# A change to a kernel

A Trainium2 kernel in Tile for eight cores. Each change is traced through the code before it is run; then its result is given, and at the end why.

## The inputs

From the reference program:

~~~python
D_MODEL = 1024
BATCH = 1
SEQ = 512
DEPTH = 2
HEAD_DIM = 64
NSA_HEADS = 8
NSA_GROUPS = 2
NSA_HPG = NSA_HEADS // NSA_GROUPS
CMP_LEN = 32
CMP_STRIDE = 16
CMP_HIDDEN = 256
SEL_BLK = 64
N_SEL = 16
WINDOW = 512
DSA_HEADS = 8
DSA_KV_RANK = 128
IDX_HEADS = 8
IDX_DIM = 64
DSA_TOPK = 256
DIFF_HEADS = 8
DIFF_DIM = 64
D_FF = 4 * D_MODEL
NUM_BUCKETS = 32
MAX_DISTANCE = 128
REL_HEADS = NSA_HEADS + DSA_HEADS
QBLK = 128
N_EVEN = (DEPTH + 1) // 2
N_ODD = DEPTH // 2
ALPHA = (2 * DEPTH) ** 0.25
BETA = (8 * DEPTH) ** -0.25
NEG_INF = -1e30
BIG = 1e9
EPS = 1e-5
NSA_Q = NSA_HEADS * HEAD_DIM
NSA_KV = 2 * NSA_GROUPS * HEAD_DIM
NSA_GATE = NSA_HEADS * 3
DSA_Q = DSA_HEADS * HEAD_DIM
EVEN_SIZES = (NSA_Q, NSA_KV, NSA_KV, NSA_KV, NSA_GATE, DSA_Q, DSA_KV_RANK, IDX_HEADS * IDX_DIM, IDX_DIM, IDX_HEADS)
EVEN_IN = sum(EVEN_SIZES)
EVEN_OUT = NSA_Q + DSA_HEADS * HEAD_DIM
ODD_IN = 3 * DIFF_HEADS * 2 * DIFF_DIM
ODD_OUT = DIFF_HEADS * 2 * DIFF_DIM
~~~

The reference program's inputs, by name, type and shape, before any split over the cores:

~~~text
x: bfloat16 [1, 512, 1024]
c: bfloat16 [1, 1024]
rel_bias: bfloat16 [32, 16]
ada_w: bfloat16 [2, 1024, 6144]
ada_b: bfloat16 [2, 6144]
ln_g: bfloat16 [2, 2, 1024]
ln_b: bfloat16 [2, 2, 1024]
ev_w_in: bfloat16 [1, 1024, 2528]
ev_w_out: bfloat16 [1, 1024, 1024]
nsa_pe_k: bfloat16 [1, 32, 64]
nsa_pe_v: bfloat16 [1, 32, 64]
nsa_w1_k: bfloat16 [1, 2048, 256]
nsa_w2_k: bfloat16 [1, 256, 64]
nsa_w1_v: bfloat16 [1, 2048, 256]
nsa_w2_v: bfloat16 [1, 256, 64]
dsa_kv_norm: bfloat16 [1, 128]
dsa_w_uk: bfloat16 [1, 128, 8, 64]
dsa_w_uv: bfloat16 [1, 128, 8, 64]
od_w_in: bfloat16 [1, 1024, 3072]
od_w_out: bfloat16 [1, 1024, 1024]
diff_lam: bfloat16 [1, 4, 64]
diff_subln: bfloat16 [1, 128]
mlp_w1: bfloat16 [2, 1024, 4096]
mlp_w2: bfloat16 [2, 4096, 1024]
~~~

## The kernel

This version passes the check below. Parts that the changes do not touch are left out, as marked.

~~~python
import math
import numpy as np
import ml_dtypes
import concourse.bass as bass
from concourse import mybir
BF = mybir.dt.bfloat16
F32 = mybir.dt.float32
ALU = mybir.AluOpType
ACTF = mybir.ActivationFunctionType
AX = mybir.AxisListType
G8 = [list(range(8))]
ALL = ("core_a", "core_b", "hbm")
NEG = -1e30
EPS = 1e-5
# ... lines 15 to 30 left out
def _consts():
# ... lines 32 to 67 left out
    ident = np.eye(128, dtype=np.float32)
    pk = np.concatenate([ident[::-1], esel.reshape(128, 512)], axis=1)
    f1 = np.concatenate([stack, hmask.reshape(128, 24)], axis=1)
    f2 = np.concatenate([kst, esel[:64].reshape(64, 512)], axis=1)
    return dict(E=E.astype(bf), Er=Er.astype(bf), ident=ident.astype(bf), pk=pk.astype(bf), f1=f1, f2=f2.astype(np.float32),
                cmask=cmask.astype(bf))
def kernel(tc, ins, outs):
    nc = tc.nc
    V, A, P, T, S = nc.vector, nc.scalar, nc.gpsimd, nc.tensor, nc.sync
    C = {k: nc.inline_tensor(np.ascontiguousarray(v), name="cst_" + k) for k, v in _consts().items()}
    pid = S.partition_id()
    def bound(v, hi):
        return nc.s_assert_within(v, 0, hi, skip_runtime_bounds_check_because="a function of the core index, which is below 8")
    g_of = bound(pid >> 2, 1)
    with tc.sbuf_pool(name="sb", bufs=1) as sb, tc.sbuf_pool(name="wk", bufs=2) as wk, \
            tc.psum_pool(name="mm", bufs=4) as pmm, tc.psum_pool(name="pt", bufs=2) as ppt, \
            tc.psum_pool(name="po", bufs=2) as ppo, tc.tile_pool(name="dr", bufs=1, space=bass.MemoryType.DRAM) as dr:
        def mmt(shape=(128, 512), dt=F32):
            return pmm.tile(list(shape), dt, tag="mm", name="mmt")
        def ptt(shape=(128, 512), dt=F32):
            return ppt.tile(list(shape), dt, tag="pt", name="ptt")
        def pot(shape=(128, 512), dt=F32):
            return ppo.tile(list(shape), dt, tag="po", name="pot")
        SHARE = {}
        for tag, names in {
            "s0": "ysb ysd", "s1": "wiq yrb yrd", "s2": "w1ck wd", "s3": "w1cv", "s4": "w1_0 w1_1", "s5": "adaw1 w2_0 w2_1",
            "he": "hT hea heb hec", "hd": "adaw0 hdb hdd", "e0": "jk hof za zb zc zd", "e1": "wq da db dc dd", "e2": "wkv nna nnb nnc nnd",
            "e3": "xo xna xnb xnc xnd", "e4": "wik qd", "e5": "ike fo", "e6": "sqa sqb sqc sqd sqk", "e7": "hoa hob hoc hod kvs", "e8": "qs rsk", "e9": "hd2h vdT", "ea": "hd2l vd", "eb": "qr frl", "ec": "zqa zqb zqc zqd", "ed": "xha xhc", "ee": "xla xlc frs", "ef": "meana meanb meanc meand", "eg": "rstda rstdb rstdc rstdd",
        }.items():
            for n in names.split():
                SHARE[n] = (tag, 1)
        for n in "adaw2 wo0 wo1 fe".split():
            SHARE[n] = ("wo", 2)
        for n in "abcd":
            SHARE["af" + n + "x"] = ("af", 2)
        def st(name, shape, dt=BF):
            if name in SHARE:
                tag, b = SHARE[name]
                return wk.tile(list(shape), dt, tag=tag, bufs=b, name=name)
            return sb.tile(list(shape), dt, name=name)
        def load(name, shape, src, dt=BF, eng=None):
            t = st(name, shape, dt)
            (eng or S).dma_start(out=t[:], in_=src)
            return t
        def rsq(y, ps, w, mul=None):
            n = y.shape[1]
            v = wk.tile([128, n], F32, tag=f"rv{w}", bufs=2, name="rv")
            t = wk.tile([128, n], F32, tag=f"rt{w}", bufs=2, name="rt")
            if mul is None:
                V.tensor_scalar(out=v[:], in0=ps, scalar1=EPS, scalar2=None, op0=ALU.add)
            else:
                V.tensor_scalar(out=v[:], in0=ps, scalar1=mul, scalar2=EPS, op0=ALU.mult, op1=ALU.add)
            yi = y.bitcast(mybir.dt.int32)
            V.tensor_scalar(out=yi, in0=v[:].bitcast(mybir.dt.int32), scalar1=1, scalar2=None, op0=ALU.logical_shift_right)
            V.tensor_scalar(out=yi, in0=yi, scalar1=-1, scalar2=0x5F3759DF, op0=ALU.mult, op1=ALU.add)
            for _ in range(2):
                V.tensor_tensor(out=t[:], in0=y, in1=y, op=ALU.mult)
                V.scalar_tensor_tensor(out=t[:], in0=t[:], scalar=-0.5, in1=v[:], op0=ALU.mult, op1=ALU.mult)
                V.scalar_tensor_tensor(out=y, in0=t[:], scalar=1.5, in1=y, op0=ALU.add, op1=ALU.mult)
        def ag(o, i, stream=None):
            with tc.collective(replica_groups=G8, shared_outs=[o], sems=1, stream=stream) as cc:
                inc = cc.remote_dma_broadcast_einops(o, i, remote_sem=cc.sems[0], repeat="R p f -> S p R f")
                return cc.wait_inc(cc.sems[0], inc, acquire=[o])
        def a2a(o, i, stream=None):
            with tc.collective(replica_groups=G8, shared_outs=[o], sems=1, stream=stream) as cc:
                inc = cc.remote_dma_broadcast_einops(o, i, remote_sem=cc.sems[0], rearrange="R p S f -> S p R f")
                return cc.wait_inc(cc.sems[0], inc, acquire=[o])
        win = ins["ev_w_in"][0]
        x = ins["x"][0]
        EV = [None]
        def after(t, e):
            tc.add_manual_dep(t.ins, e.ins.name, mybir.DependencyInfo(mybir.DependencyClass.NoSync, mybir.DependencyReason.SCHED_ONLY), reason="issue order")
            return t
        def gload(out, src):
            t = S.dma_start(out=out, in_=src)
            if EV[0] is not None:
                tc.add_manual_dep(t.ins, EV[0].ins.name, mybir.DependencyInfo(mybir.DependencyClass.Sync, mybir.DependencyReason.DATA), reason="load order")
            return t
        dmy = st("dmy", [128, 1], F32)
        P.memset(dmy[:], 1.0)
        A.activation(out=dmy[:], in_=dmy[:], func=ACTF.Exp)
        cT = load("cT", [128, 1], ins["c"][0].rearrange("(p o) -> p o", o=1), eng=A)
        adaw0 = load("adaw0", [128, 2048], ins["ada_w"][0, :, 0:2048])
        xo = st("xo", [64, 1024])
        for i in range(4):
            S.dma_start(out=xo[16 * i:16 * i + 16, :], in_=x[bass.ds(pid * 16 + 128 * i, 16), :])
        ident = load("ident", [128, 128], C["ident"][:, :], eng=A)
        abr = load("abr", [96, 128], ins["ada_b"][:, :].flatten().rearrange("(k p) -> k p", p=128), eng=A)
        wik = st("wik", [128, 8, 128])
        S.dma_start(out=wik[:, :, 0:64], in_=win[:, 2456:2520].rearrange("(c p) f -> p c f", p=128))
        P.tensor_copy(out=wik[:, :, 64:128], in_=wik[:, :, 0:64])
        tabA = st("tabA", [33, 16])
        P.memset(tabA[:], NEG)
        S.dma_start(out=tabA[0:32, :], in_=ins["rel_bias"][:, :])
        Ert = load("Ert", [33, 528], C["Er"][bass.ds(pid, 1)].rearrange("o b y -> (o b) y"))
        onesb = st("onesb", [128, 128])
        P.memset(onesb[:], 1.0 / 1024)
        onesr = st("onesr", [128, 128])
        P.memset(onesr[:], 1.0 / 128)
        def gl(name, shape, src, dt=BF):
# ... lines 168 to 173 stand in the diff
        V.tensor_scalar(out=cf[:, 1:2], in0=cf[:, 1:2], scalar1=1.0, scalar2=None, op0=ALU.add)
        V.reciprocal(out=cf[:, 1:2], in_=cf[:, 1:2])
        V.tensor_tensor(out=cf[:, 2:3], in0=cf[:, 1:2], in1=cT[:], op=ALU.mult)
        ch = st("ch", [128, 2])
        V.tensor_copy(out=ch[:, 0:1], in_=cf[:, 2:3])
        V.tensor_tensor(out=ch[:, 1:2], in0=cf[:, 2:3], in1=ch[:, 0:1], op=ALU.subtract)
        def tr(out_ps, in_, rows):
            return T.transpose(out_ps, in_, ident[0:rows, 0:rows])
        pa = mmt((128, 96), BF)
        tr(pa[:, :], abr[:, :], 96)
        adab = st("adab", [128, 96], F32)
        A.copy(out=adab[:], in_=pa[:])
        for l in range(2):
            for k in (1, 4):
                o = 48 * l + 8 * k
                P.tensor_scalar(out=adab[:, o:o + 8], in0=adab[:, o:o + 8], scalar1=1.0, scalar2=None, op0=ALU.add)
        ada = st("ada", [128, 96], F32)
        ADM = []
        def ada_part(w, k0, n, nm, order=None):
            pp = mmt((128, n, 2))
            for k in range(n):
                t = T.matmul(pp[:, k, :], lhsT=w[:, 128 * k:128 * k + 128], rhs=ch[:], start=True, stop=True)
                if order is not None and k == 0:
                    after(t, order[0])
            mine = st("adam" + nm, [128, n], F32)
            t = V.tensor_reduce(out=mine[:], in_=pp[:], axis=AX.X, op=ALU.add)
            if order is not None and order[1] is not None:
                after(t, order[1])
            ev = st("adae" + nm, [128, 8, n], F32)
            ADM.append(t)
            w_ = ag(ev[:], mine[:], "s")
            V.tensor_reduce(out=ada[:, k0:k0 + n], in_=ev[:].rearrange("p r k -> p k r"), axis=AX.X, op=ALU.add)
            return V.tensor_tensor(out=ada[:, k0:k0 + n], in0=ada[:, k0:k0 + n], in1=adab[:, k0:k0 + n], op=ALU.add)
        ada_part(adaw0, 0, 16, "a")
        EV[0] = ADM[0]
# ... lines 209 to 213 left out
        po = mmt((128, 8, 64), BF)
        for c in range(8):
            tr(po[:, c, :], xo[:, 128 * c:128 * c + 128], 64)
        xres = st("xres", [128, 8, 64], F32)
        A.copy(out=xres[:], in_=po[:])
        def bc64(v):
            return v.unsqueeze(2).to_broadcast([128, v.shape[1], 64])
# ... lines 221 to 236 left out
        V.tensor_copy(out=iks[:, 0, :], in_=pik[:])
        EV[0] = V.tensor_tensor(out=iks[:, 1, :], in0=pik[:], in1=iks[:, 0, :], op=ALU.subtract)
# ... lines 239 to 244 left out
        for o, w in ((0, 512), (512, 16)):
            pf = mmt((16, w))
# ... lines 247 to 249 left out
        A.dma_start(out=frd[:], in_=frs[:])
# ... lines 251 to 254 left out
        P.tensor_copy(out=knf[:], in_=knorm[:])
# ... lines 256 to 268 left out
        BTl = st("BTl", [128, 2, 512])
# ... lines 270 to 272 left out
        per = st("per", [32, 128])
# ... lines 274 to 277 left out
        for nm in ("k", "v"):
# ... lines 279 to 282 left out
        for hp in range(4):
            pq = mmt((128, 64))
# ... lines 285 to 304 left out
        for hp in range(4):
# ... lines 306 to 309 left out
            rl = wk.tile([128, 512], F32, tag="rl", name="rl")
# ... lines 311 to 317 left out
        ps_i = ppo.tile([64, 512], F32, tag="po", name="psi")
        psi_mm = T.matmul(ps_i[:], lhsT=stack, rhs=acc[:], start=True, stop=True)
        work = st("work", [64, 512], F32)
        V.tensor_tensor(out=work[:], in0=ps_i[:], in1=cm[:], op=ALU.add)
# ... lines 322 to 326 left out
        V.tensor_reduce(out=bs[:, 0:1], in_=ps_i[:], axis=AX.X, op=ALU.max)
        V.tensor_reduce(out=bs[:, 1:2], in_=ps_i[:], axis=AX.X, op=ALU.min)
        V.tensor_tensor(out=bs[:, 2:3], in0=bs[:, 0:1], in1=bs[:, 1:2], op=ALU.subtract)
        V.tensor_scalar(out=dl[:], in0=kst, scalar1=bs[:, 2:3], scalar2=None, op0=ALU.mult)
        V.tensor_tensor(out=bs[:, 3:4], in0=bs[:, 1:2], in1=dl[:, 0:1], op=ALU.add)
        V.scalar_tensor_tensor(out=bs[:, 4:5], in0=dl[:, 0:1], scalar=-2.0, in1=bs[:, 1:2], op0=ALU.mult, op1=ALU.subtract)
# ... lines 333 to 347 left out
        V.tensor_tensor(out=bs[:, 6:7], in0=bs[:, 1:2], in1=dl[:, 16:17], op=ALU.add)
        V.tensor_scalar(out=jk[:], in0=work[:], scalar1=bs[:, 6:7], scalar2=0.0, op0=ALU.is_ge, op1=ALU.add, accum_out=bs[:, 7:8])
        V.scalar_tensor_tensor(out=jk[:], in0=jk[:], scalar=-1e38, in1=work[:], op0=ALU.mult, op1=ALU.add)
        V.tensor_scalar(out=bs[:, 8:9], in0=bs[:, 7:8], scalar1=-1.0, scalar2=127.0, op0=ALU.mult, op1=ALU.add)
        V.tensor_scalar(out=bs[:, 8:9], in0=bs[:, 8:9], scalar1=7.0, scalar2=None, op0=ALU.min)
        m8 = st("m8", [64, 8], F32)
        V.max(out=m8[:], in_=jk[:])
        m8b = st("m8b", [64, 8], F32)
        V.scalar_tensor_tensor(out=m8b[:], in0=kst[:, 17:25], scalar=bs[:, 8:9], in1=m8[:], op0=ALU.is_equal, op1=ALU.mult, accum_out=bs[:, 9:10])
        M = st("M", [128, 512])
# ... lines 358 to 360 left out
        pk = mmt()
# ... lines 362 to 365 left out
        A.copy(out=kvs[:].rearrange("p (i r j) -> p i r j", i=4, r=8), in_=pk[:].rearrange("p (r i j) -> p i r j", r=8, i=4))
        kv = st("kv", [128, 8, 512])
        EV[0] = ag(kv[:], kvs[:], "b")
        pq = mmt()
# ... lines 370 to 374 left out
        A.copy(out=wukT[:], in_=pw[:])
        qt = st("qt", [128, 512])
        A.mul(out=qt[:], in_=pq[:], mul=0.125)
        P.tensor_copy(out=qs[:, :, 0, :], in_=qt[:].rearrange("p (s f) -> p s f", s=8))
        pl = mmt()
        T.matmul(pl[:], lhsT=wukT[:], rhs=qt[:], start=True, stop=True)
        A.copy(out=qs[:, :, 1, :], in_=pl[:].rearrange("p (s f) -> p s f", s=8))
# ... lines 382 to 393 left out
        flip, esel = pk_[:, 0:128], pk_[:, 128:640].rearrange("p (i m) -> p i m", i=4)
# ... lines 395 to 405 left out
        wo0 = st("wo0", [128, 8, 1024])
# ... lines 407 to 410 left out
        w1 = [None, None]
        w2 = [None, None]
# ... lines 413 to 417 left out
        for u in (3, 5):
            pv = ptt((128, 512), BF)
            for b in range(4):
                tr(pv[:, 128 * b:128 * b + 128], kv[:, u, 128 * b:128 * b + 128], 128)
            vt[u] = st(f"vt{u}", [128, 4, 128])
            after(SG[3 if u == 3 else 4], A.copy(out=vt[u][:].rearrange("p b f -> p (b f)"), in_=pv[:]))
        qbd = st("qbd", [128, 4, 8, 16])
        P.memset(qbd[:], 0.0)
        for g in range(2):
            r = slice(64 * g, 64 * g + 64)
            P.tensor_copy(out=qbd[r, :, 4 * g:4 * g + 4, :], in_=qr[r, 4 * g:4 * g + 4, 0:64].rearrange("p h (i j) -> p i h j", i=4))
        qlb = st("qlb", [128, 4, 8, 16])
        P.tensor_copy(out=qlb[:], in_=qr[:, :, 64:128].rearrange("p h (i j) -> p i h j", i=4))
        pgg = mmt((64, 24))
        n = 0
        for hx in (hoh, hol):
            for c in range(8):
                t = T.matmul(pgg[:], lhsT=hx[:, c, :], rhs=wgi[:, c, 0:24], start=(n == 0), stop=(n == 15))
                if n == 0:
                    after(t, psi_mm)
                n += 1
        gi = st("gi", [64, 24], F32)
        A.copy(out=gi[:], in_=pgg[:])
        pge = mmt((128, 4, 24))
        for i in range(4):
            T.matmul(pge[:, i, :], lhsT=eself[:, i, :], rhs=gi[:], start=True, stop=True)
        gm = st("gm", [128, 4, 24], F32)
        for i in range(4):
            V.tensor_tensor(out=gm[:, i, :], in0=pge[:, i, :], in1=hmask, op=ALU.mult)
        gate = st("gate", [128, 4, 3], F32)
        V.tensor_reduce(out=gate[:], in_=gm[:].rearrange("p i (h b) -> p i b h", b=3), axis=AX.X, op=ALU.add)
        V.tensor_scalar(out=gate[:], in0=gate[:], scalar1=-1.0, scalar2=80.0, op0=ALU.mult, op1=ALU.min)
        after(A.activation(out=gate[:], in_=gate[:], func=ACTF.Exp), SG[3])
        V.tensor_scalar(out=gate[:], in0=gate[:], scalar1=1.0, scalar2=None, op0=ALU.add)
        V.reciprocal(out=gate[:], in_=gate[:])
        vld = st("vld", [128, 1], F32)
        P.tensor_scalar(out=vld[:], in0=BTn[:, 415:416], scalar1=-1e29, scalar2=None, op0=ALU.is_gt)
        V.tensor_tensor(out=gate[:, 0, 0:1], in0=gate[:, 0, 0:1], in1=vld[:], op=ALU.mult)
        perT = mmt((128, 32), BF)
        tr(perT[:], per[:], 32)
        ph = mmt((64, 3, 31))
        for u in range(2):
            after(SG[3], A.copy(out=ksh[:, u, 2, 0:32:2], in_=perT[:, 16 * u:16 * u + 16]))
            for c in range(16):
                T.matmul(ph[32 * u:32 * u + 32], lhsT=w1c[u][:, c, :], rhs=ksh[:, u, :, 2 * c:2 * c + 481:16], start=(c == 0), stop=(c == 15))
        uu = st("uu", [64, 3, 62], F32)
        A.copy(out=uu[:, 2, 0:1], in_=ph[:, 2, 0:1])
        A.activation(out=uu[:, 0, :], in_=ph[:, 0:2, :].rearrange("p g n -> p (g n)"), func=ACTF.Identity, bias=uu[:, 2, 0:1], scale=1.0)
        P.tensor_tensor(out=uu[:, 1, :], in0=uu[:, 0, :], in1=uu[:, 0, :], op=ALU.mult)
# ... lines 467 to 472 stand in the diff
        hde = st("hde", [64, 8, 62])
        EV[0] = ag(hde[:], hid[:], "s")
        adaw2 = gl("adaw2", [128, 6144], ins["ada_w"][1, :, :])
        wd = st("wd", [128, 8, 3, 128])
        for k in range(3):
            gload(wd[:, :, k, :], ins["od_w_in"][0][:, bass.ds(pid * 128 + 1024 * k, 128)].rearrange("(c p) f -> p c f", p=128))
        kraw = kv[:, 6, :]
        sqk = st("sqk", [128, 512])
        P.tensor_tensor(out=sqk[:], in0=kraw, in1=kraw, op=ALU.mult)
        pss = mmt((128, 4))
        for b in range(4):
            T.matmul(pss[:, b:b + 1], lhsT=sqk[:, 128 * b:128 * b + 128], rhs=onesr[:, 0:1], start=True, stop=True)
        rs = st("rsk", [128, 4], F32)
        rsq(rs[:], pss[:], "k")
        kg = st("kg", [128, 128])
        P.tensor_scalar(out=kg[:], in0=ident[:], scalar1=knf[:], scalar2=None, op0=ALU.mult)
        pck = mmt((128, 4, 128))
        for b in range(4):
            T.matmul(pck[:, b, :], lhsT=kraw[:, 128 * b:128 * b + 128], rhs=kg[:], start=True, stop=True)
        ck = st("ck", [128, 4, 128])
        V.tensor_tensor(out=ck[:], in0=pck[:], in1=rs[:].unsqueeze(2).to_broadcast([128, 4, 128]), op=ALU.mult)
        pv = mmt((128, 512), BF)
        for b in range(4):
            tr(pv[:, 128 * b:128 * b + 128], ck[:, b, :], 128)
# ... lines 497 to 508 stand in the diff
                T.matmul(j[:], lhsT=ident[:], rhs=rhs, start=True, stop=True)
        def attn(mms, W, gsc, eng):
            ps = mmt((128, W))
            for n, (l, r) in enumerate(mms):
                T.matmul(ps[:], lhsT=l, rhs=r, start=(n == 0), stop=(n == len(mms) - 1))
            nm = wk.tile([128, 4], F32, tag="nm", bufs=6, name="nm")
            V.tensor_reduce(out=nm[:, 0:1], in_=ps[:], axis=AX.X, op=ALU.max, negate=True)
            pe = wk.tile([128, 512], BF, tag="pe", bufs=8, name="pe")
            LX[0] = A.activation(out=pe[:, 0:W], in_=ps[:], func=ACTF.Exp, bias=nm[:, 0:1], scale=1.0, accum_out=nm[:, 1:2])
            dg = wk.tile([128, 128], BF, tag="dg", bufs=12, name="dg")
            V.reciprocal(out=nm[:, 2:3], in_=nm[:, 1:2])
            if gsc is None:
                eng.tensor_scalar(out=dg[:], in0=ident[:], scalar1=nm[:, 2:3], scalar2=None, op0=ALU.mult)
            else:
                eng.tensor_scalar(out=dg[:], in0=ident[:], scalar1=gsc, scalar2=nm[:, 2:3], op0=ALU.mult, op1=ALU.mult)
            return pe, dg
        TL = [None]
        def transp(pairs, nb, eng):
            pt = ptt((128, nb, 128))
            for b in range(nb):
                for n, (pe, dg) in enumerate(pairs):
                    TL[0] = T.matmul(pt[:, b, :], lhsT=pe[:, 128 * b:128 * b + 128], rhs=dg[:], start=(n == 0), stop=(n == len(pairs) - 1))
            pT = wk.tile([128, 4, 128], BF, tag="pT", bufs=6, name="pT")
            if eng is A:
                A.copy(out=pT[:, 0:nb, :], in_=pt[:])
            else:
                V.tensor_copy(out=pT[:, 0:nb, :], in_=pt[:])
            return pT
        oT = st("oT", [128, 8, 4, 16])
        osw = st("osw", [128, 4, 4, 16], F32)
        PVL = [None]
        def nsa_sw(i):
            W = 128 * (i + 1)
# ... lines 542 to 544 left out
            for bi, (uk, uvv) in enumerate(((2, 3), (4, 5))):
                pe, dg = attn([(ql, kv[:, uk, 0:W]), (ident[:], BTn[:, u0:512])], W, gate[:, i, bi + 1:bi + 2], P)
                pT_ = transp([(pe, dg)], i + 1, A if bi else V)
                ptl.append((pT_, vt[uvv], TL[0]))
            PVL[0] = ptl[1][2]
            o = pot((128, 128))
            seq = [(v[:, b, :], pT[:, b, :]) for pT, v, _ in ptl for b in range(i + 1)]
            for n, (l, r) in enumerate(seq):
                T.matmul(o[:], lhsT=l, rhs=r, start=(n == 0), stop=(n == len(seq) - 1))
            for g in range(2):
                r = slice(64 * g, 64 * g + 64)
                A.copy(out=osw[r, :, i, :], in_=o[r, 64 * g:64 * g + 64].rearrange("p (h j) -> p h j", h=4))
        pec = st("pec", [128, 4, 128])
        P.memset(pec[:], 0.0)
        def nsa_cmp():
# ... lines 560 to 572 left out
            for i in range(4):
                dg = wk.tile([128, 128], BF, tag="dg", bufs=12, name="dg")
                (P if i % 2 else V).tensor_scalar(out=dg[:], in0=ident[:], scalar1=gate[:, i, 0:1], scalar2=nmc[:, i, 2:3], op0=ALU.mult, op1=ALU.mult)
                T.matmul(ptc[:, i, :], lhsT=pec[:, i, :], rhs=dg[:], start=True, stop=True)
            pT = wk.tile([128, 4, 128], BF, tag="pT", bufs=6, name="pT")
# ... lines 578 to 596 left out
        A.mul(out=kcT[:], in_=pkc[:], mul=0.5)
# ... lines 598 to 603 left out
        A.mul(out=vc[0:31, :].rearrange("p (g d) -> p g d", g=2), in_=pvc[:], mul=0.5)
        lp = st("lp", [128, 2, 64], F32)
        P.tensor_tensor(out=lp[:], in0=lamr[:, 0:4:2, :], in1=lamr[:, 1:4:2, :], op=ALU.mult)
        le = st("le", [128, 4], F32)
        V.tensor_reduce(out=le[:, 0:2], in_=lp[:], axis=AX.X, op=ALU.add)
        A.activation(out=le[:, 2:4], in_=le[:, 0:2], func=ACTF.Exp)
        nlam = st("nlam", [128, 1], F32)
        P.tensor_tensor(out=nlam[:], in0=le[:, 3:4], in1=le[:, 2:3], op=ALU.subtract)
        P.tensor_scalar(out=nlam[:], in0=nlam[:], scalar1=LAM_INIT, scalar2=None, op0=ALU.subtract)
        sbl = st("sbl", [128, 1], F32)
        P.tensor_scalar(out=sbl[:], in0=subl[:], scalar1=1.0 - LAM_INIT, scalar2=None, op0=ALU.mult)
        frl = st("frl", [2, 640])
        for o, w in ((0, 512), (512, 128)):
            pf = mmt((2, w))
# ... lines 618 to 620 left out
        S.dma_start(out=fld[:], in_=frl[:])
# ... lines 622 to 627 left out
        A.copy(out=lnT[:], in_=pln[:])
        lnA = st("lnA", [128, 64], F32)
        A.mul(out=lnA[:], in_=pln[:], mul=ALPHA)
# ... lines 631 to 634 left out
        def lng(l, k):
            return lnT[:, 16 * l + 8 * k:16 * l + 8 * k + 8]
        def lga(l, k):
            return lnA[:, 16 * l + 8 * k:16 * l + 8 * k + 8]
        def lba(l, k):
            return lnA[:, 32 + 16 * l + 8 * k:32 + 16 * l + 8 * k + 8]
        def lnb(l, k):
            return lnT[:, 32 + 16 * l + 8 * k:32 + 16 * l + 8 * k + 8]
        def bcc(v):
            return v.unsqueeze(1).to_broadcast([128, 8, 64])
        def plus1(name, v):
            t = st(name, [128, 8], F32)
            P.tensor_scalar(out=t[:], in0=v, scalar1=1.0, scalar2=None, op0=ALU.add)
            return t
        def hvec(name, l, k, sh, sc):
            gg = st(name + "g", [128, 8], F32)
            bb = st(name + "b", [128, 8], F32)
            P.tensor_tensor(out=gg[:], in0=lng(l, k), in1=sc, op=ALU.mult)
            P.tensor_tensor(out=bb[:], in0=lnb(l, k), in1=sc, op=ALU.mult)
            P.tensor_tensor(out=bb[:], in0=bb[:], in1=sh, op=ALU.add)
            return gg, bb
        g1a = plus1("g1a", adac(0, 2))
        g2a = plus1("g2a", adac(0, 5))
        hv1 = hvec("hv1", 0, 0, adac(0, 3), adac(0, 4))
        xra = st("xra", [128, 8, 64], F32)
        P.tensor_scalar(out=xra[:], in0=xres[:], scalar1=ALPHA, scalar2=None, op0=ALU.mult)
        ar = ada_part(adaw2, 48, 48, "c", (TL[0], None))
        olT = st("olT", [128, 8, 4, 16])
        for i in range(4):
            W = 128 * (i + 1)
            ql = qlb[:, i].rearrange("p h j -> p (h j)")
            pe, dg = attn([(ql, ckT[:, 0:W]), (ident[:], BTd[:, 384 - 128 * i:512]), (esel[:, i, :], M[:, 0:W])][:3 if i else 2], W, None, V)
            pT = transp([(pe, dg)], i + 1, A)
            o = pot((128, 128))
            for b in range(i + 1):
                T.matmul(o[:], lhsT=ck[:, b, :], rhs=pT[:, b, :], start=(b == 0), stop=(b == i))
            V.tensor_copy(out=olT[:, :, i, :], in_=o[:].rearrange("p (h j) -> p h j", h=8))
        pov = mmt((128, 4, 64))
        for h in range(8):
            g = h // 4
            T.matmul(pov[64 * g:64 * g + 64, h % 4, :], lhsT=wuv[:, h, :], rhs=olT[:, h].rearrange("p i j -> p (i j)"), start=True, stop=True)
# ... lines 676 to 859 stand in the diff
~~~

## The check

Each version is built for the chip and then run in the instruction-level simulator with its race detector on. The run must end, and the outputs must be finite and agree with the reference within bounds. A version can fail by a data race, a semaphore race, a deadlock, NaN or inf, wrong values, a read of memory that it has not written, or a refusal by the build. The simulator fills memory that was never written with NaN and refuses most reads of bytes that still belong to an earlier tile. Tile gives a tile its slot at its first write; tiles of one tag take their slots in the order in which the code first writes them, while other ready work may be reordered; a deadlock over slots is found when the kernel is built.

## Change 1, to the kernel above

~~~diff
--- before.py
+++ after.py
@@ -168,6 +168,8 @@
             t = st(name, shape, dt)
             gload(t[:], src)
             return t
+        epsb = st("epsb", [128, 1], F32)
+        P.memset(epsb[:], EPS)
         cf = st("cf", [128, 4], F32)
         V.tensor_scalar(out=cf[:, 0:1], in0=cT[:], scalar1=-1.0, scalar2=80.0, op0=ALU.mult, op1=ALU.min)
         A.activation(out=cf[:, 1:2], in_=cf[:, 0:1], func=ACTF.Exp)
@@ -467,6 +469,9 @@
         P.tensor_scalar(out=uu[:, 1, :], in0=uu[:, 1, :], scalar1=0.044715, scalar2=1.0, op0=ALU.mult, op1=ALU.add)
         P.tensor_tensor(out=uu[:, 1, :], in0=uu[:, 1, :], in1=uu[:, 0, :], op=ALU.mult)
         A.activation(out=uu[:, 1, :], in_=uu[:, 1, :], func=ACTF.Tanh, scale=0.7978845608028654)
+        lnx = st("lnx", [128, 1], F32)
+        A.activation(out=lnx[0:64, :], in_=uu[:, 1, 0:1], func=ACTF.Square)
+        A.activation(out=lnx[0:64, :], in_=lnx[0:64, :], func=ACTF.Ln, bias=epsb[0:64, :])
         hid = st("hid", [64, 62])
         P.tensor_scalar(out=uu[:, 1, :], in0=uu[:, 1, :], scalar1=1.0, scalar2=None, op0=ALU.add)
         P.tensor_tensor(out=hid[:], in0=uu[:, 1, :], in1=uu[:, 0, :], op=ALU.mult)
@@ -497,12 +502,6 @@
         ckT = st("ckT", [128, 512])
         A.copy(out=ckT[:], in_=pv[:])
         LX = [None]
-        tch = st("tch", [128, 2], F32)
-        P.memset(tch[:], 1.0)
-        epsb = st("epsb", [128, 1], F32)
-        P.memset(epsb[:], EPS)
-        def table(func, dep):
-            return after(A.activation(out=tch[:, 0:1], in_=tch[:, 1:2], func=func), dep)
         def warm(rhs, n):
             j = ptt((128, rhs.shape[1]))
             for _ in range(n):
@@ -676,184 +675,259 @@
         V.tensor_copy(out=oT[:, 4:8].rearrange("p c i j -> p c (i j)"), in_=pov[:])
         def flt(t):
             return t.rearrange("p c f -> p (c f)")
-        HV = (slice(0, 4), slice(4, 8))
-        def bch(v):
-            return v.unsqueeze(1).to_broadcast([128, 4, 64])
-        SQ = [None]
-        def norm(zs, zq, nm):
-            pm = mmt((128, 2, 64))
-            for c in range(8):
-                T.matmul(pm[:], lhsT=onesb[:], rhs=zq[:, :, c, :], start=(c == 0), stop=(c == 7))
-            warm(flt(zq[:, 0]), 6)
-            mean = st("mean" + nm, [128, 64], F32)
-            A.copy(out=mean[:], in_=pm[:, 0, :])
-            var = st("var", [128, 64], F32)
-            sd = st("sd", [128, 64], F32)
-            V.scalar_tensor_tensor(out=var[:], in0=mean[:], scalar=-1.0, in1=mean[:], op0=ALU.mult, op1=ALU.mult)
-            V.tensor_tensor(out=var[:], in0=var[:], in1=pm[:, 1, :], op=ALU.add)
-            V.tensor_scalar(out=var[:], in0=var[:], scalar1=0.0, scalar2=None, op0=ALU.max)
-            SQ[0] = A.activation(out=sd[:], in_=var[:], func=ACTF.Sqrt, bias=epsb[:], scale=1.0)
-            d = st("d" + nm, [128, 8, 64], F32)
-            rstd = st("rstd" + nm, [128, 64], F32)
-            V.tensor_tensor(out=d[:, HV[0]], in0=zs[0], in1=bch(mean[:]), op=ALU.subtract)
-            V.reciprocal(out=rstd[:], in_=sd[:])
-            return d, rstd, mean
-        def affine(zz, nm, gg, bb, out, done):
-            d, rstd, mean = norm(zz[0], zz[1], nm)
-            nn = st("nn" + nm, [128, 8, 64], F32)
-            t = None
-            for h in range(2):
-                q = HV[h]
-                if h:
-                    after(V.tensor_tensor(out=d[:, q], in0=zz[0][1], in1=bch(mean[:]), op=ALU.subtract), t)
-                V.tensor_tensor(out=nn[:, q], in0=d[:, q], in1=bch(rstd[:]), op=ALU.mult)
-                for c in range(4 * h, 4 * h + 4):
-                    if c % 4 < 2:
-                        t = V.tensor_scalar(out=out[:, c, :], in0=nn[:, c, :], scalar1=gg[:, c:c + 1], scalar2=bb[:, c:c + 1], op0=ALU.mult, op1=ALU.add)
-                    else:
-                        A.activation(out=out[:, c, :], in_=nn[:, c, :], func=ACTF.Identity, scale=gg[:, c:c + 1], bias=bb[:, c:c + 1])
-                done(h)
-            return nn
-        def post(zz, l, k, gg, bb, nm):
-            ho = st("ho" + nm, [128, 8, 64])
-            he = st("he" + nm, [128, 2, 8, 256])
-            def done(h):
-                EV[0] = ag(he[:, h], flt(ho[:, HV[h]]))
-            nn = affine(zz, nm, gg, bb, ho, done)
-            warm(flt(ho[:]), 7)
-            xn = st("xn" + nm, [128, 8, 64], F32)
-            tx = st("af" + nm + "x", [128, 8, 64], F32)
-            P.tensor_tensor(out=tx[:], in0=nn[:], in1=bc64(lga(l, k)), op=ALU.mult)
-            P.tensor_tensor(out=xn[:], in0=tx[:], in1=bc64(lba(l, k)), op=ALU.add)
-            return xn, [he[:, c // 4].rearrange("p r (c f) -> p r c f", c=4)[:, :, c % 4, :] for c in range(8)]
-        def outproj(wo, oTv, g1, xr, nm):
-            z = st("z" + nm, [128, 8, 64], F32)
-            zq = st("zq" + nm, [128, 2, 8, 64])
-            for hf in range(2):
-                q = HV[hf]
-                pp = mmt((128, 4, 64))
-                for co in range(4):
+        def bcf(v):
+            return v.unsqueeze(2).to_broadcast([128, 8, 32])
+        def bct(v):
+            return v.unsqueeze(1).to_broadcast([128, 8, 32])
+        def syn(t, e):
+            tc.add_manual_dep(t.ins, e.ins.name, mybir.DependencyInfo(mybir.DependencyClass.Sync, mybir.DependencyReason.DATA), reason="issue order")
+            return t
+        class Ln:
+            def __init__(self, nm, fin=False):
+                self.nm = nm
+                self.zq = st("zq" + nm, [128, 2, 2, 8, 32])
+                self.d = st("d" + nm, [128, 2, 8, 32], F32)
+                self.dg = st("nn" + nm, [128, 2, 8, 32], F32)
+                self.rstd = st("rstd" + nm, [128, 2, 32], F32)
+                self.ho = st("ho" + nm, [128, 2, 8, 32])
+                self.he = None if fin else st("he" + nm, [128, 2, 8, 256])
+                self.xn = None if fin else st("xn" + nm, [128, 2, 8, 32], F32)
+                self.z = [None, None]
+                self.hop = [None, None]
+            def stats(self, h, gate=None):
+                pm = mmt((128, 2, 32))
+                for c in range(8):
+                    t = T.matmul(pm[:], lhsT=onesb[:], rhs=self.zq[:, h, :, c, :], start=(c == 0), stop=(c == 7))
+                    if c == 0 and gate is not None:
+                        after(t, gate)
+                self.pm = pm
+                return t
+            def norm(self, h, gg, bb):
+                pm = self.pm
+                msq = wk.tile([128, 32], F32, tag="msq", bufs=2, name="msq")
+                var = wk.tile([128, 32], F32, tag="var", bufs=2, name="var")
+                lv = wk.tile([128, 32], F32, tag="lv", bufs=2, name="lv")
+                A.activation(out=msq[:], in_=pm[:, 0, :], func=ACTF.Square)
+                mean = wk.tile([128, 32], F32, tag="mean", bufs=2, name="mean")
+                A.copy(out=mean[:], in_=pm[:, 0, :])
+                V.tensor_tensor(out=var[:], in0=pm[:, 1, :], in1=msq[:], op=ALU.subtract)
+                V.tensor_scalar(out=var[:], in0=var[:], scalar1=0.0, scalar2=None, op0=ALU.max)
+                A.activation(out=lv[:], in_=var[:], func=ACTF.Ln, bias=epsb[:], scale=1.0)
+                A.activation(out=self.rstd[:, h], in_=lv[:], func=ACTF.Exp, scale=-0.5)
+                V.tensor_tensor(out=self.d[:, h], in0=self.z[h], in1=bct(mean[:]), op=ALU.subtract)
+                V.tensor_tensor(out=self.dg[:, h], in0=self.d[:, h], in1=bcf(gg), op=ALU.mult)
+                V.tensor_tensor(out=self.dg[:, h], in0=self.dg[:, h], in1=bct(self.rstd[:, h]), op=ALU.mult)
+                self.hop[h] = V.tensor_tensor(out=self.ho[:, h], in0=self.dg[:, h], in1=bcf(bb), op=ALU.add)
+            def send(self, h):
+                EV[0] = ag(self.he[:, h], flt(self.ho[:, h]))
+            def rhs(self, h, c):
+                return self.he[:, h].rearrange("p r (c f) -> p r c f", c=8)[:, :, c, :]
+            def resid(self, h, l, k, e, hilo=None):
+                tx = wk.tile([128, 8, 32], F32, tag="tx", bufs=2, name="tx")
+                syn(P.tensor_tensor(out=tx[:], in0=self.d[:, h], in1=bct(self.rstd[:, h]), op=ALU.mult), e)
+                P.tensor_tensor(out=tx[:], in0=tx[:], in1=bcf(lga(l, k)), op=ALU.mult)
+                P.tensor_tensor(out=self.xn[:, h], in0=tx[:], in1=bcf(lba(l, k)), op=ALU.add)
+                if hilo is not None:
+                    P.tensor_copy(out=hilo[0][:, h], in_=self.xn[:, h])
+                    P.tensor_tensor(out=hilo[1][:, h], in0=self.xn[:, h], in1=hilo[0][:, h], op=ALU.subtract)
+        def outproj(L, h, wo, rhs, g1, xr, zt, gate=None):
+            pp = mmt((128, 8, 32))
+            for co in range(8):
+                for c in range(8):
+                    t = T.matmul(pp[:, co, :], lhsT=wo[:, c, 128 * co:128 * co + 128], rhs=rhs(c), start=(c == 0), stop=(c == 7))
+                    if gate is not None and co == 0 and c == 0:
+                        after(t, gate)
+            V.tensor_tensor(out=zt[:, h], in0=pp[:], in1=bcf(g1), op=ALU.mult)
+            V.tensor_tensor(out=zt[:, h], in0=zt[:, h], in1=xr, op=ALU.add)
+            A.copy(out=L.zq[:, h, 0], in_=zt[:, h])
+            V.tensor_tensor(out=L.zq[:, h, 1], in0=zt[:, h], in1=zt[:, h], op=ALU.mult)
+            L.z[h] = zt[:, h]
+            return t
+        class Mlp:
+            def __init__(self, l, src, dst, g2, xr):
+                self.l, self.src, self.dst, self.g2, self.xr = l, src, dst, g2, xr
+                nm = dst.nm
+                self.hd = st("hd" + nm, [128, 2, 4, 256])
+                self.ys = st("ys" + nm, [128, 2, 8, 8, 32])
+                self.yr = st("yr" + nm, [128, 2, 8, 256])
+            def up(self, h, gate=None):
+                for m in range(4):
+                    ph = mmt((128, 256))
                     for c in range(8):
-                        T.matmul(pp[:, co, :], lhsT=wo[:, c, 512 * hf + 128 * co:512 * hf + 128 * co + 128], rhs=oTv(c), start=(c == 0), stop=(c == 7))
-                V.tensor_tensor(out=z[:, q], in0=pp[:], in1=g1[:, q].unsqueeze(2).to_broadcast([128, 4, 64]), op=ALU.mult)
-                V.tensor_tensor(out=z[:, q], in0=z[:, q], in1=xr[:, q], op=ALU.add)
-                A.copy(out=zq[:, 0, q], in_=z[:, q])
-                A.activation(out=zq[:, 1, q], in_=z[:, q], func=ACTF.Square)
-            return [z[:, q] for q in HV], zq
-        def mlp(l, he, g2, xr, nm):
-            hd = st("hd" + nm, [128, 4, 512])
-            phs = [mmt() for m in range(4)]
-            for h in range(2):
+                        t = T.matmul(ph[:], lhsT=w1[self.l][:, c, 128 * m:128 * m + 128], rhs=self.src.rhs(h, c), start=(c == 0), stop=(c == 7))
+                        if gate is not None and m == 0 and c == 0:
+                            after(t, gate)
+                    rt = wk.tile([128, 256], F32, tag="rl", name="rt")
+                    A.activation(out=rt[:], in_=ph[:], func=ACTF.Relu)
+                    V.tensor_tensor(out=self.hd[:, h, m, :], in0=rt[:], in1=rt[:], op=ALU.mult)
+                return t
+            def down(self, h, c, gate=None):
+                py = mmt((128, 256))
                 for m in range(4):
-                    for c in range(4 * h, 4 * h + 4):
-                        T.matmul(phs[m][:], lhsT=w1[l][:, c, 128 * m:128 * m + 128], rhs=he[c], start=(c == 0), stop=(c == 7))
-            for m in range(4):
-                rt = wk.tile([128, 512], F32, tag="rl", name="rt")
-                A.activation(out=rt[:], in_=phs[m][:], func=ACTF.Relu)
-                V.tensor_tensor(out=hd[:, m, :], in0=rt[:], in1=rt[:], op=ALU.mult)
-            ys = st("ys" + nm, [128, 2, 8, 4, 64])
-            yr = st("yr" + nm, [128, 2, 8, 256])
-            for c in range(8):
-                py = mmt()
-                for m in range(4):
-                    pl_ = T.matmul(py[:], lhsT=w2[l][:, m, 128 * c:128 * c + 128], rhs=hd[:, m, :], start=(m == 0), stop=(m == 3))
+                    t = T.matmul(py[:], lhsT=w2[self.l][:, m, 128 * c:128 * c + 128], rhs=self.hd[:, h, m, :], start=(m == 0), stop=(m == 3))
+                    if gate is not None and m == 0:
+                        after(t, gate)
                 src = py[:].rearrange("p (s f) -> p s f", s=8)
-                dst = ys[:, c // 4, :, c % 4, :]
+                dst = self.ys[:, h, :, c, :]
                 if c % 2:
-                    V.tensor_scalar(out=dst, in0=src, scalar1=g2[:, c:c + 1], scalar2=None, op0=ALU.mult)
+                    V.tensor_scalar(out=dst, in0=src, scalar1=self.g2[:, c:c + 1], scalar2=None, op0=ALU.mult)
                 else:
-                    A.activation(out=dst, in_=src, func=ACTF.Copy, scale=g2[:, c:c + 1])
-                if c % 4 == 3:
-                    a2a(yr[:, c // 4], ys[:, c // 4].rearrange("p s c f -> p s (c f)"))
-            zq = st("zq" + nm, [128, 2, 8, 64])
-            zs = []
-            for h in range(2):
+                    A.activation(out=dst, in_=src, func=ACTF.Copy, scale=self.g2[:, c:c + 1])
+                return t
+            def swap(self, h):
+                a2a(self.yr[:, h], self.ys[:, h].rearrange("p s c f -> p s (c f)"))
+            def sum(self, h, gate):
                 pz = pot((128, 256))
-                t = T.matmul(pz[:], lhsT=ident[:], rhs=flt(xr[0][:, HV[h]]), start=True, stop=False)
-                after(t, pl_)
-                T.matmul(pz[:], lhsT=ident[:], rhs=flt(xr[1][:, HV[h]]), start=False, stop=False)
+                after(T.matmul(pz[:], lhsT=ident[:], rhs=flt(self.xr[0][:, h]), start=True, stop=False), gate)
+                T.matmul(pz[:], lhsT=ident[:], rhs=flt(self.xr[1][:, h]), start=False, stop=False)
                 for r in range(8):
-                    t = T.matmul(pz[:], lhsT=ident[:], rhs=yr[:, h, r, :], start=False, stop=(r == 7))
-                if h == 0:
-                    warm(ys[:, 1, 0:2].rearrange("p s c f -> p (s c f)"), 5)
-                A.copy(out=flt(zq[:, 0, HV[h]]), in_=pz[:])
-                A.activation(out=flt(zq[:, 1, HV[h]]), in_=pz[:], func=ACTF.Square)
-                zs.append(pz[:].rearrange("p (c f) -> p c f", c=4))
-            return zs, zq
-        def hilo(xn, nm):
-            h = st("xh" + nm, [128, 8, 64])
-            l = st("xl" + nm, [128, 8, 64])
-            P.tensor_copy(out=h[:], in_=xn[:])
-            P.tensor_tensor(out=l[:], in0=xn[:], in1=h[:], op=ALU.subtract)
-            return h, l
-        table(ACTF.Sqrt, LX[0])
-        z = outproj(wo0, lambda c: oT[:, c].rearrange("p i j -> p (i j)"), g1a, xra, "a")
-        xr, he = post(z, 0, 0, hv1[0], hv1[1], "a")
+                    t = T.matmul(pz[:], lhsT=ident[:], rhs=self.yr[:, h, r, :], start=False, stop=(r == 7))
+                V.tensor_copy(out=flt(self.dst.zq[:, h, 0]), in_=pz[:])
+                A.activation(out=flt(self.dst.zq[:, h, 1]), in_=pz[:], func=ACTF.Square)
+                self.dst.z[h] = pz[:].rearrange("p (c f) -> p c f", c=8)
+                return t
+            def run(self, gg, bb, done):
+                t = self.up(0)
+                for c in range(8):
+                    t = self.down(0, c, t)
+                self.swap(0)
+                t = self.up(1, t)
+                t = self.down(1, 0, t)
+                t = self.sum(0, t)
+                t = self.down(1, 1, t)
+                t = self.down(1, 2, t)
+                t = self.stats_(0, t)
+                for c in range(3, 8):
+                    t = self.down(1, c, t)
+                    if c == 3:
+                        self.dst.norm(0, gg, bb)
+                        done(0)
+                self.swap(1)
+                return t
+            def stats_(self, h, t):
+                return self.dst.stats(h, t)
         g1b = plus1("g1b", adac(1, 2))
         g2b = plus1("g2b", adac(1, 5))
         hv2 = hvec("hv2", 0, 1, adac(1, 0), adac(1, 1))
         hv3 = hvec("hv3", 1, 0, adac(1, 3), adac(1, 4))
-        z = mlp(0, he, g2a, hilo(xr, "a"), "b")
-        xr, he = post(z, 0, 1, hv2[0], hv2[1], "b")
-        table(ACTF.Exp, SQ[0])
+        def xhl(nm):
+            return st("xh" + nm, [128, 2, 8, 32]), st("xl" + nm, [128, 2, 8, 32])
+        La = Ln("a")
+        za = st("za", [128, 2, 8, 32], F32)
+        t = None
+        for h in range(2):
+            t = outproj(La, h, wo0, lambda c: oT[:, c, 2 * h:2 * h + 2].rearrange("p i j -> p (i j)"), g1a, xra[:, :, 32 * h:32 * h + 32], za, t)
+        for h in range(2):
+            La.stats(h)
+            La.norm(h, hv1[0], hv1[1])
+            La.send(h)
+        hla = xhl("a")
+        for h in range(2):
+            La.resid(h, 0, 0, La.hop[1], hla)
+        warm(flt(La.ho[:, 0]), 12)
+        Lb = Ln("b")
+        Ma = Mlp(0, La, Lb, g2a, hla)
+        tl = Ma.run(hv2[0], hv2[1], Lb.send)
         wo1 = gl("wo1", [128, 8, 1024], ins["od_w_out"][0].rearrange("(c p) f -> p c f", p=128))
         load_mlp(1)
         qd = st("qd", [128, 2, 512])
         P.memset(qd[:], 0.0)
         kd = st("kd", [128, 512])
         vd = st("vd", [128, 4, 128])
-        pq, pk, pvd = mmt(), mmt(), mmt()
-        for h in range(2):
-            for k, pd in enumerate((pq, pk, pvd)):
-                for c in range(4 * h, 4 * h + 4):
-                    T.matmul(pd[:], lhsT=wd[:, c, k, :], rhs=he[c], start=(c == 0), stop=(c == 7))
-        for m in range(2):
-            r = slice(64 * m, 64 * m + 64)
-            A.activation(out=qd[r, m].rearrange("p (i r j) -> p i r j", i=4, r=8), in_=pq[r, :].rearrange("p (r i j) -> p i r j", r=8, i=4), func=ACTF.Copy, scale=0.125)
-        V.tensor_copy(out=kd[:].rearrange("p (i r j) -> p i r j", i=4, r=8), in_=pk[:].rearrange("p (r i j) -> p i r j", r=8, i=4))
         vdT = st("vdT", [128, 512])
-        A.copy(out=vdT[:].rearrange("p (i r j) -> p i r j", i=4, r=8), in_=pvd[:].rearrange("p (r i j) -> p i r j", r=8, i=4))
-        pvt = ptt((128, 512), BF)
-        for i in range(4):
-            tr(pvt[:, 128 * i:128 * i + 128], vdT[:, 128 * i:128 * i + 128], 128)
-        A.copy(out=vd[:].rearrange("p b f -> p (b f)"), in_=pvt[:])
-        od = st("od", [128, 8, 64])
-        pod = pot((128, 4, 128))
+        od = st("od", [128, 2, 8, 32])
+        orr = st("orr", [128, 2, 8, 32])
         ss = st("ss", [128, 3, 4], F32)
         sqo = st("sqo", [128, 4, 128])
-        for i in range(4):
-            W = 128 * (i + 1)
-            prs = []
-            for m in range(2):
-                prs.append(attn([(qd[:, m, 128 * i:128 * i + 128], kd[:, 0:W]), (flip, BTl[:, m, 384 - 128 * i:512])], W, nlam[:] if m else None, V))
-            pT = transp(prs, i + 1, A if i % 2 else V)
-            for b in range(i + 1):
-                T.matmul(pod[:, i, :], lhsT=pT[:, b, :], rhs=vd[:, b, :], start=(b == 0), stop=(b == i))
-        table(ACTF.Sqrt, LX[0])
-        for i in range(4):
-            A.activation(out=sqo[:, i, :], in_=pod[:, i, :], func=ACTF.Square, accum_out=ss[:, 0, i:i + 1])
-        A.activation(out=ss[:, 1, :], in_=ss[:, 0, :], func=ACTF.Sqrt, bias=epsb[:], scale=1.0 / 128)
-        V.reciprocal(out=ss[:, 2, :], in_=ss[:, 1, :])
         of = st("of", [128, 4, 128])
-        V.tensor_tensor(out=of[:], in0=pod[:], in1=ss[:, 2, :].unsqueeze(2).to_broadcast([128, 4, 128]), op=ALU.mult)
-        pox = ptt((128, 4, 128), BF)
-        for i in range(4):
-            tr(pox[:, i, :], of[:, i, :], 128)
-        V.tensor_scalar(out=od[:].rearrange("p s (i j) -> p i s j", i=4), in0=pox[:].rearrange("p i (s j) -> p i s j", s=8), scalar1=sbl[:], scalar2=None, op0=ALU.mult)
-        orr = st("orr", [128, 8, 64])
-        a2a(orr[:], od[:])
-        z = outproj(wo1, lambda c: orr[:, c, :], g1b, xr, "c")
-        xr, he = post(z, 1, 0, hv3[0], hv3[1], "c")
-        z = mlp(1, he, g2b, hilo(xr, "c"), "d")
-        xo_ = st("xout", [128, 8, 64])
-        fo = st("fo", [64, 2, 512])
-        fe = st("fe", [64, 2, 8, 512])
+        def dproj(h, k, gate):
+            pd = mmt((128, 256))
+            for c in range(8):
+                t = T.matmul(pd[:], lhsT=wd[:, c, k, :], rhs=Lb.rhs(h, c), start=(c == 0), stop=(c == 7))
+                if c == 0:
+                    after(t, gate)
+            w = slice(256 * h, 256 * h + 256)
+            def pi(v):
+                return v.rearrange("p (i r j) -> p i r j", i=2, r=8)
+            def po(v):
+                return v.rearrange("p (r i j) -> p i r j", r=8, i=2)
+            if k == 0:
+                for m in range(2):
+                    r = slice(64 * m, 64 * m + 64)
+                    A.activation(out=pi(qd[r, m, w]), in_=po(pd[r, :]), func=ACTF.Copy, scale=0.125)
+            elif k == 1:
+                V.tensor_copy(out=pi(kd[:, w]), in_=po(pd[:]))
+            else:
+                A.copy(out=pi(vdT[:, w]), in_=po(pd[:]))
+                pvt = ptt((128, 256), BF)
+                for i in range(2):
+                    tr(pvt[:, 128 * i:128 * i + 128], vdT[:, 256 * h + 128 * i:256 * h + 128 * i + 128], 128)
+                V.tensor_copy(out=vd[:, 2 * h:2 * h + 2].rearrange("p b f -> p (b f)"), in_=pvt[:])
+            return t
+        def datt(h):
+            pod = pot((128, 2, 128))
+            q = slice(2 * h, 2 * h + 2)
+            for i in range(2 * h, 2 * h + 2):
+                W = 128 * (i + 1)
+                prs = []
+                for m in range(2):
+                    prs.append(attn([(qd[:, m, 128 * i:128 * i + 128], kd[:, 0:W]), (flip, BTl[:, m, 384 - 128 * i:512])], W, nlam[:] if m else None, V))
+                pT = transp(prs, i + 1, A if i % 2 else V)
+                for b in range(i + 1):
+                    T.matmul(pod[:, i % 2, :], lhsT=pT[:, b, :], rhs=vd[:, b, :], start=(b == 0), stop=(b == i))
+            for i in range(2):
+                A.activation(out=sqo[:, 2 * h + i, :], in_=pod[:, i, :], func=ACTF.Square, accum_out=ss[:, 0, 2 * h + i:2 * h + i + 1])
+            A.activation(out=ss[:, 1, q], in_=ss[:, 0, q], func=ACTF.Ln, bias=epsb[:], scale=1.0 / 128)
+            A.activation(out=ss[:, 2, q], in_=ss[:, 1, q], func=ACTF.Exp, scale=-0.5)
+            V.tensor_tensor(out=of[:, q], in0=pod[:], in1=ss[:, 2, q].unsqueeze(2).to_broadcast([128, 2, 128]), op=ALU.mult)
+            pox = ptt((128, 2, 128), BF)
+            for i in range(2):
+                t = tr(pox[:, i, :], of[:, 2 * h + i, :], 128)
+            V.tensor_scalar(out=od[:, h].rearrange("p s (i j) -> p i s j", i=2), in0=pox[:].rearrange("p i (s j) -> p i s j", s=8), scalar1=sbl[:], scalar2=None, op0=ALU.mult)
+            a2a(orr[:, h], od[:, h])
+            return t
+        t = dproj(0, 0, tl)
+        t = dproj(0, 1, t)
+        t = Ma.sum(1, t)
+        t = dproj(0, 2, t)
+        Lb.stats(1, t)
+        Lb.norm(1, hv2[0], hv2[1])
+        Lb.send(1)
+        Lb.resid(0, 0, 1, Lb.hop[0])
+        Lb.resid(1, 0, 1, Lb.hop[1])
+        t0 = datt(0)
+        t = dproj(1, 0, t0)
+        t = dproj(1, 1, t)
+        t = dproj(1, 2, t)
+        Lc = Ln("c")
+        zc = st("zc", [128, 2, 8, 32], F32)
+        t = outproj(Lc, 0, wo1, lambda c: orr[:, 0, c, :], g1b, Lb.xn[:, 0], zc)
+        t1 = datt(1)
+        Lc.stats(0)
+        Lc.norm(0, hv3[0], hv3[1])
+        Lc.send(0)
+        hlc = xhl("c")
+        Lc.resid(0, 1, 0, Lc.hop[0], hlc)
+        outproj(Lc, 1, wo1, lambda c: orr[:, 1, c, :], g1b, Lb.xn[:, 1], zc)
+        Lc.stats(1)
+        Lc.norm(1, hv3[0], hv3[1])
+        Lc.send(1)
+        Lc.resid(1, 1, 0, Lc.hop[1], hlc)
+        Ld = Ln("d", True)
+        Mc = Mlp(1, Lc, Ld, g2b, hlc)
+        fo = st("fo", [32, 2, 1024])
+        fe = st("fe", [32, 2, 8, 1024])
         def fin(h):
-            pf = mmt((64, 4, 128), BF)
-            for c in range(4):
-                tr(pf[:, c, :], xo_[:, 4 * h + c, :], 128)
+            pf = mmt((32, 8, 128), BF)
+            for c in range(8):
+                tr(pf[:, c, :], Ld.ho[:, h, c, :], 128)
             A.copy(out=fo[:, h], in_=pf[:].rearrange("p c f -> p (c f)"))
             ag(fe[:, h], fo[:, h])
-            for i in range(4):
-                (A if i % 2 else S).dma_start(out=outs[0][0, 128 * i:128 * i + 128, 512 * h:512 * h + 512].rearrange("(r j) f -> j r f", r=8), in_=fe[16 * i:16 * i + 16, h])
-        affine(z, "d", lng(1, 1), lnb(1, 1), xo_, fin)
+            for i in range(2):
+                o = 256 * h + 128 * i
+                (A if i else S).dma_start(out=outs[0][0, o:o + 128, :].rearrange("(r j) f -> j r f", r=8), in_=fe[16 * i:16 * i + 16, h])
+        t = Mc.run(lng(1, 1), lnb(1, 1), fin)
+        Mc.sum(1, t)
+        Ld.stats(1)
+        Ld.norm(1, lng(1, 1), lnb(1, 1))
+        fin(1)
~~~

### Trace

1. The hunks in order.
 - Setup: `epsb` and its memset move up, before `cf`.
 - After Tanh: new `lnx` [128,1], one Square and one `ACTF.Ln` on 64 partitions.
 - Before `warm`: `tch`, the old `epsb` and `table` go.
 - Tail: the channel halves (4 chunks × 64 tokens) become token halves (8 chunks × 32 tokens), with classes `Ln` and `Mlp`, functions `outproj`, `dproj` and `datt`, and a new `fin`. New `wk` tags are `msq`, `var`, `lv`, `mean` and `tx`. The names `zq, d, nn, rstd, ho, he, xn, hd, ys, yr` keep their `SHARE` tags. `fo` becomes [32,2,1024] and `fe` becomes [32,2,8,1024]. PSUM tags `mm` (4), `pt` (2) and `po` (2) are used as before.

2. `epsb` and `lnx`. `P.memset(epsb[:], EPS)` writes all 128 rows before any read. `lnx[0:64]` is written by Square from `uu[:, 1, 0:1]`, which Tanh has just written. Ln takes tanh² + 1e-5, which is above zero. Nothing reads the result, so it closes.

3. Index maps. `oT[:, c, 2 * h:2 * h + 2]` gives 2×16 = 32 columns, and `xra[:, :, 32 * h:32 * h + 32]` names the same tokens. `he[:, h]` holds 8 cores × (8×32), and `rhs(h, c)` is [128,8,32] = 256 columns for `ph`. `down` views `py` as s=8, f=32 and writes `ys[:, h, :, c, :]`. `swap` sends 8×256 into `yr[:, h]`, and `sum` adds 8 slices of 256. `dproj` reorders (r i j) with 8·2·16 = 256 into (i r j) at `256 * h`. `datt(0)` reads keys up to 256 and value blocks 0 and 1, which `dproj(0, …)` wrote. `datt(1)` reads up to 512, after `dproj(1, 2)`. In `fin`, row 16i+j of core r goes to token 256h+128i+16r+j. All agree.

4. Does the Ln/Exp form keep the statistics finite? `var` is clamped at 0 and EPS is added as bias, so Ln sees at least 1e-5, and exp(-0.5·ln v) is the reciprocal root. The same holds for `ss`, with scale 1/128. The residual is d·rstd·lga + lba, as before. This closes.

5. Could a one-slot tag deadlock? `xnb` and `xnc` share `e3`. `Lc.resid(0, …)` first writes `xnc`, yet `outproj(Lc, 1, …, Lb.xn[:, 1], zc)`, later in the code, still reads `xnb`. So the Pool write waits for that Vector read. The Vector read needs `orr[:, 1]`, `wo1` and an `mm` bank, and none of them needs `xnc` or `hlc`; other ready work may go ahead. There is a wait but no cycle. For the other tags, `heb` is last read by `dproj(1, 2)` before `Lc.send(0)`, `zqb` by `Lb.stats(1)`, and `db` and `rstdb` by `Lb.resid(1, …)`. Each comes before the next tile's first write.

6. PSUM. `pz` of half 0 is held in `po` until `Lb.norm(0)`, and half 1 until `Lb.norm(1)`; `pod` follows, so two slots suffice. In `run` the `mm` order is py, py, py, pm, py…, and `pm` is emptied by `norm(0)`, which depends on no later `py`. The bf16 `pf` is 8×128×2 = 2048 B, one bank. GpSimd reads only SBUF in `resid`. These close.

7. Do the new shapes fit SBUF? `fe` was [64,2,8,512]: 16384 B per partition. It is now 2×8×1024×2 = 32768 B. Its entry is `SHARE[n] = ("wo", 2)`, and slots of one tag take the size of the largest tile, so `wo` goes from 2×16384 to 2×32768 B, up 32768 B. Using 32 partitions rather than 64 saves nothing, since space is reserved on all partitions. `fo` goes from 2048 to 4096 B. The Trainium skill's SBUF page gives about 208 KiB usable per partition, 212992 B. A sum is needed.

8. Shared tags, in bytes.
 - `wo` 65536; `s0`, `s1`, `s4`, `s5`, `he` 8192 each (`ys`, `yr`, w1 as 8×512, w2 as 4×1024, `he`) = 40960; `s2` (wd) 6144; `hd` 4096. Subtotal 116736.
 - `e0`–`e4` 5×2048 = 10240; `e5` 4096; `e6`, `e7`, `e9`, `ea`, `ed`, `ee` at least 1024 each = 6144; `e8` 2048; `eb` 2560; `ec` 2048; `eg` 256. Subtotal 27392.
 - `pe` 8×1024, `dg` 12×256, `pT` 6×1024, `rl` 2×2048, `tx` 2×1024, four small tags 1024. Subtotal 24576.
 Together 168704.

9. Single tiles with printed shapes: kv 8192; xres, xra, work and BTl 8192; M 1024; oT, olT, osw 3072; qbd, qlb 2048; qt 1024; vt 2048; ck, ckT 2048; kd, od, orr, of, sqo 5120; pec 1024; hde 992; ada, adab 768; adae for the two printed parts 2048; Ert 1056; uu 744; lp 512; onesb, onesr, ident, abr, kg 1280; gm 384; lnA 256. Subtotal 41832, running total 210536.

10. Some tiles have left-out allocations, but their uses bound them. `ksh[:, u, :, 2 * c:2 * c + 481:16]` needs 2×3×511 bf16 elements, about 6132 B. `pk_` is 640 bf16 = 1280. `f2` is at least 25+512 fp32 columns, 2148 if loaded whole. `wuv` is 1024, `BTn` 1024, `BTd` 1024, `lamr` 512. None of these names is in `SHARE`. That adds about 13140 B, for roughly 223680 B, some 11 KB above 212992, with `cm`, `acc`, `hoh` and `hol` not yet counted. `ksh` alone already passes the limit.

11. Is the sum consistent with the passing version? Undo the growth: minus 32768 for `wo`, minus 2048 for `e5`, minus 3072 for the new small tags, plus 4096 for the old `af` pair and 1024 for `xout`. That leaves about 190900 B before the uncounted tiles, which fits. So the method does not contradict the passing code, and the excess comes from `fe`.

12. Weighing. Indices, values, slot order and PSUM hold. The space overrun is met first, when the build places the pools, and on every schedule. A few tiles are estimated from their uses, but the margin is larger than a small error there. `bcf(gg)` calling `unsqueeze` on a tile rather than on a view is left undecided and carries no weight. Forecast: the build refuses the kernel for lack of SBUF space, because `fe` doubles both `wo` slots.

Verdict before the run: the build refuses it (chance of passing: 13 in 100).

### Result

The version was refused by the build.

~~~text
ValueError: Not enough space for pool "wk" with 169.59375 kb per partition, max_allocated=0 in MemoryType.SB. There was 140.3125 kb per partition left
Pool allocated at kernel.py:94
~~~

## Trying a fix

Step 7 found it. The message gives "wk" 169.59375 kb against 140.3125 kb left, 29.28125 kb too much; the doubled `fe` in the two `wo` slots adds 32 kb. One 16384-byte `fe` per token half restores that, keeping both halves' sends.

~~~diff
--- before.py
+++ after.py
@@ -917,5 +917,4 @@
         Mc = Mlp(1, Lc, Ld, g2b, hlc)
         fo = st("fo", [32, 2, 1024])
-        fe = st("fe", [32, 2, 8, 1024])
         def fin(h):
             pf = mmt((32, 8, 128), BF)
@@ -923,8 +922,9 @@
                 tr(pf[:, c, :], Ld.ho[:, h, c, :], 128)
             A.copy(out=fo[:, h], in_=pf[:].rearrange("p c f -> p (c f)"))
-            ag(fe[:, h], fo[:, h])
+            fe = st("fe", [32, 8, 1024])
+            ag(fe[:], fo[:, h])
             for i in range(2):
                 o = 256 * h + 128 * i
-                (A if i else S).dma_start(out=outs[0][0, o:o + 128, :].rearrange("(r j) f -> j r f", r=8), in_=fe[16 * i:16 * i + 16, h])
+                (A if i else S).dma_start(out=outs[0][0, o:o + 128, :].rearrange("(r j) f -> j r f", r=8), in_=fe[16 * i:16 * i + 16])
         t = Mc.run(lng(1, 1), lnb(1, 1), fin)
         Mc.sum(1, t)
~~~

"wk" falls to 137.59375 kb, 2.71875 kb below what is left. Tag `wo` now holds one more tile: the first `fe` takes a slot that `wo0` or `adaw2` freed, the second may take that of `wo1`, whose last reader `outproj(Lc, 1, ...)` comes earlier, so no cycle. The main risk is a second fault in the rewritten tail, such as a slot deadlock around `xnc` or a race among the split collectives, which the space refusal hid. Chance of passing: 60 in 100.

The patched version passed the check.

The run confirms that the patched version fits, ends and agrees with the reference; it was not run on a chip. The patch cures the overrun and keeps the token halves and both sends. It gives up nothing that the change set out to do; it adds one tile under `wo`, so the second half's `fe` also needs a free slot there. The feared slot deadlock around `xnc` and races in the tail did not show.

## Why change 1 failed

The rule is Tile's: tiles of one tag share `bufs` slots, each sized to the largest tile of the tag, and every pool must fit in what is left per partition. Before the change, `fe` as `[64, 2, 8, 512]` in bf16 was no larger than `wo0` and `wo1`, 8×1024×2 bytes each, so no tile of the tag raised its slots above the weights' own size.

On a chip. The build refuses this version, so no program exists and nothing reaches a chip.

The trace in hindsight. The forecast was right. Step 7 decided it, and steps 8 to 10 summed the space. Step 8's 168704 B covers only tiles of pool `wk` and leaves out `rv`, `rt` and `nm`, among others; the message's figure is 173664 B, 4960 B more. One entry of step 8 is wrong: 2560 B for `eb` is `frl` counted as fp32, but `st("frl", [2, 640])` takes the default bf16, 1280 B. The printed slices of `qr` bound `eb` only at 8×128 elements, 2048 B in bf16. A slip of 512 B does not change the forecast. Step 10 bounded some tiles from below by their uses and left others uncounted, so its 11 KB excess is also low. The patched version keeps the calls of `bcf(gg)`, so step 12's open doubt is settled there. The `xnb` and `xnc` wait of step 5, which the trace closed as no cycle, also stands in the patched version, which passed.

To carry over. When a tile is reshaped under a shared tag, recompute its bytes per partition and multiply any growth of the largest tile by the tag's `bufs`, then compare with the space left; fewer partitions do not offset a longer row.
